# A change to a kernel

A Trainium2 kernel in Tile. Each change is traced through the code before it is run; then its result is given, and at the end why.

## The inputs

From the reference program:

~~~python
D_MODEL = 1024
BATCH = 1
SEQ = 1024
DEPTH = 1
DEC_BATCH = 1
DEC_SEQ = 1024
PAST_LEN = 128
N_MEM = 256
DA_HEADS = 4
DA_DH = D_MODEL // 16
DA_DV = 2 * DA_DH
DA_W = DA_HEADS * DA_DV
CV_W = D_MODEL // 4
CONV_K = 3
MX_HEADS = 4
MX_DH = D_MODEL // 16
MX_W = MX_HEADS * MX_DH
MIX_W = DA_W + CV_W + MX_W
QK_W = 2 * DA_HEADS * DA_DH
SPLITS = (QK_W, QK_W, DA_W, DA_W, CV_W, CV_W, CV_W, CV_W, MX_W, MX_W)
IN_W = sum(SPLITS)
ROPE_THETA = 500000.0
ROT_DIM = DA_DH // 4
Q_BLOCK = 128
ALPHA = (2 * DEPTH) ** 0.25
BETA = (8 * DEPTH) ** -0.25
LN_EPS = 1e-5
kernel_name = "hybrid_diffattn_shortconv_memxattn_encoder"
_first_inputs = setup_inputs
_narrow_inputs = setup_inputs
~~~

The reference program's inputs, by name, type and shape:

~~~text
x_prompt: float32 [1, 1024, 1024]
x_sample: float32 [1, 1024, 1024]
mem_prompt: float32 [1, 256, 1024]
mem_sample: float32 [1, 256, 1024]
in_ln_g: float32 [1024]
in_ln_b: float32 [1024]
w_in: float32 [1, 1024, 3584]
w_mem_kv: float32 [1, 1024, 512]
lam_q1: float32 [1, 64]
lam_k1: float32 [1, 64]
lam_q2: float32 [1, 64]
lam_k2: float32 [1, 64]
subln_g: float32 [1, 128]
conv_w: float32 [1, 3, 256]
w_o: float32 [1, 1024, 1024]
ln_g: float32 [1, 1024]
ln_b: float32 [1, 1024]
~~~

## The kernel

This version passes the check below. Parts that the changes do not touch are left out, as marked.

~~~python
import heapq
import math
from contextlib import ExitStack
import numpy as np
import concourse.bass as bass
import concourse.tile as tile
from concourse import mybir
from concourse.masks import make_identity
from concourse._compat import with_exitstack
F32 = mybir.dt.float32
F32R = mybir.dt.float32r
AF = mybir.ActivationFunctionType
ALU = mybir.AluOpType
AX = mybir.AxisListType
PSUM = bass.MemoryType.PSUM
DRAM = bass.MemoryType.DRAM
P = 128
D = 1024
S = 1024
HS = 512
KB = D // P
H = 4
DH = 64
NMEM = 256
ROT = 16
THETA = 500000.0
ALPHA = 2.0 ** 0.25
EPS = 1e-5
LAM_INIT = 0.8 - 0.6 * math.exp(0.0)
QSCALE = DH ** -0.5
Q0, K0, V0, G0 = 0, 512, 1024, 1536
CB, CC, CH, CG = 2048, 2304, 2560, 2816
QM, GM = 3072, 3328
MKV = 3584
SETS = (("A", 1), ("B", 1), ("N", 6), ("V", 4), ("G", 4), ("CB", 2), ("CC", 2), ("CH", 2), ("CG", 2),
        ("QM", 2), ("GM", 2), ("MK", 2), ("MV", 2))
TILE = {}
# ... lines 38 to 40 left out
NT = len(TILE)
def column_order():
    hc = np.arange(8)[:, None] * DH
    tiles = []
# ... lines 45 to 53 left out
def rope_tables():
# ... lines 55 to 57 left out
    for i, f in enumerate((np.cos, np.sin)):
        t = f(ang).astype(np.float32).T
        full = np.tile(t, (16, 1))
# ... lines 61 to 64 left out
class Flow:
    def __init__(self):
        self.t, self.n, self.due = 0.0, 0, []
    def pe(self, ns):
        self.t += ns
        while self.due and self.due[0][0] <= self.t:
            heapq.heappop(self.due)[2]()
    def after(self, ns, fn):
        done = []
        def once():
            if not done:
                done.append(True)
                fn()
        self.n += 1
        heapq.heappush(self.due, (self.t + ns, self.n, once))
        return once
    def flush(self):
        while self.due:
            self.t = max(self.t, self.due[0][0])
            heapq.heappop(self.due)[2]()
@with_exitstack
def encoder(ctx, tc, x0, x1, xt1, memt, wt, wo, cols, lam4, rope, ln_rows, y0, y1):
    nc = tc.nc
    X, Y = (x0, x1), (y0, y1)
    fl = Flow()
    after = fl.after
    ctx.enter_context(tc.manual_schedule())
    pool = ctx.enter_context(tc.tile_pool(name="sb", bufs=1))
    dram = ctx.enter_context(tc.tile_pool(name="dr", bufs=1, space=DRAM))
    psS = ctx.enter_context(tc.tile_pool(name="psS", bufs=2, space=PSUM))
    psF = ctx.enter_context(tc.tile_pool(name="psF", bufs=2, space=PSUM))
    psT = ctx.enter_context(tc.tile_pool(name="psT", bufs=1, space=PSUM))
    psO = ctx.enter_context(tc.tile_pool(name="psO", bufs=1, space=PSUM))
    BUFS = dict(wraw=2, wh=2, wl=2, raw=2, kst=3, qraw=2, qd=3, vh=2, vl=2, e0=7, e1=2, th=2, tl=2,
                ev=4, gt=2, og=2, sq=1, rb=1, xt=2, cu=1, cy=1, cs=1, small=16)
    def sb(shape, dt, tag, name):
        return pool.tile(shape, dt, tag=tag, name=name, bufs=BUFS.get(tag, 1))
    dma = nc.sync.dma_start
    V, G, A, T = nc.vector, nc.gpsimd, nc.scalar, nc.tensor
    def hi_of(out, x, scale=1.0):
        G.tensor_scalar(out, x, scale, 1.0, op0=ALU.mult, op1=ALU.mult)
    def lo_of(out, x, hi, eng=None):
        (eng or V).tensor_tensor(out, x, hi.bitcast(F32), op=ALU.subtract)
    def flat(t, offset, ap):
        return bass.AP(tensor=t.tensor, offset=t.offset + offset, ap=ap)
    const = {}
    def constants():
        ident = const["ident"] = pool.tile([P, P], F32, name="ident")
        make_identity(nc, ident)
        ones = const["ones"] = pool.tile([P, 1], F32, name="ones")
        G.memset(ones, 1.0)
        mhalf = const["mhalf"] = pool.tile([P, 8], F32, name="mhalf")
        G.memset(mhalf, -0.5)
        ccol = const["ccol"] = pool.tile([P, 32], F32, name="ccol")
        dma(ccol, cols)
        lamt = const["lamt"] = sb([P, 4, DH], F32, "rb", "lamt")
        dma(lamt, flat(lam4, 0, [[0, P], [DH, 4], [1, DH]]))
    def small_constants():
        ccol, lamt = const["ccol"], const["lamt"]
        gain = const["gain"] = pool.tile([P, 1], F32, name="gain")
        V.tensor_scalar(gain, ccol[:, 22:23], 0.5 * (1.0 - LAM_INIT), None, op0=ALU.mult)
        cwh = const["cwh"] = pool.tile([P, 2, 3], F32, name="cwh")
        V.tensor_scalar(cwh, ccol[:, 16:22].rearrange("p (j k) -> p j k", j=2), 0.5, None, op0=ALU.mult)
        lpr = sb([P, 2, DH], F32, "sq", "lpr")
        V.tensor_tensor(lpr[:, 0], lamt[:, 0], lamt[:, 1], op=ALU.mult)
        V.tensor_tensor(lpr[:, 1], lamt[:, 2], lamt[:, 3], op=ALU.mult)
        ls = pool.tile([P, 2], F32, name="ls")
        V.reduce_sum(ls, lpr, axis=AX.X)
        le = pool.tile([P, 2], F32, name="le")
        A.activation(le, ls, AF.Exp)
        lam = const["lam"] = pool.tile([P, 1], F32, name="lam")
        V.tensor_scalar(lam, le[:, 0:1], le[:, 1:2], LAM_INIT, op0=ALU.subtract, op1=ALU.add)
    def dt_(shape, name):
        return dram.tile(shape, F32, name=name)
# ... lines 139 to 146 left out
    stats = [pool.tile([P, 8, 2], F32, name=f"st{g}") for g in range(2)]
    hT = {}
    def new_hT(half):
        for k in range(KB):
            for n in "hl":
                hT[n, k, half] = sb([P, HS], F32R, f"{n}{k}_{half}", f"hT{n}{k}_{half}")
    def row_stats(g, t, xt):
        st = stats[g]
        bs = sb([P, 2, 6], F32, "small", "bs")
        for j in range(2):
            V.bn_stats(bs[:, j, :], xt[:, j * HS:(j + 1) * HS])
        mv = sb([P, 2], F32, "small", "mv")
        V.bn_aggr(mv, bs)
        ve = sb([P, 1], F32, "small", "ve")
        G.tensor_scalar(ve, mv[:, 1:2], 1.0, EPS, op0=ALU.mult, op1=ALU.add)
        G.tensor_tensor(st[:, t, 1:2], ve, const["mhalf"][:, 0:1], op=ALU.pow)
        G.tensor_scalar(st[:, t, 0:1], mv[:, 0:1], -1.0, 1.0, op0=ALU.mult, op1=ALU.mult)
    def load_x():
        xs = []
        for t in range(8):
            x = sb([P, D], F32, "e0", "x")
            dma(x, X[0][t * P:(t + 1) * P, :])
            xs.append(x)
            if t == 3:
                weights_load(("A", 0))
                weights_load(("B", 0))
            yield xs
    def norm_tile(t, x):
        row_stats(0, t, x)
        st = stats[0]
        V.tensor_scalar(x, x, st[:, t, 0:1], st[:, t, 1:2], op0=ALU.add, op1=ALU.mult)
    def norm_transpose(half, xs):
        gcol, bcol = const["ccol"][:, 0:8], const["ccol"][:, 8:16]
        new_hT(half)
        for kb in range(KB):
            pt = psF.tile([P, HS], F32, tag="f", name="pt")
            for i in range(4):
                T.transpose(pt[:, i * P:(i + 1) * P], xs[4 * half + i][:, kb * P:(kb + 1) * P], const["ident"])
            hf = sb([P, HS], F32, "ev", "hf")
            A.activation(hf, pt, AF.Identity, bias=bcol[:, kb:kb + 1], scale=gcol[:, kb:kb + 1])
            hi_of(hT["h", kb, half], hf)
            lo_of(hT["l", kb, half], hf, hT["h", kb, half])
    def stats_step(t):
        x = sb([P, D], F32, "raw", "xs")
        dma(x, X[1][t * P:(t + 1) * P, :])
        def run():
            row_stats(1, t, x)
            if t == 7:
                for i in range(2):
                    after(2000, lambda i=i: dma(flat(st_d, i * S, [[1, P], [P, 8]]), stats[1][:, :, i]))
        after(5000, run)
    def second_norm(half, gap):
        gcol, bcol = const["ccol"][:, 0:8], const["ccol"][:, 8:16]
        rows = sb([P, 2, HS], F32, "cu" if half else "cy", "strow")
        dma(rows, flat(st_d, half * HS, [[0, P], [S, 2], [1, HS]]))
        new_hT(half)
        c = slice(half * HS, half * HS + HS)
        def step(kb):
            x = sb([P, HS], F32, "xt", "xt")
            dma(x, xt1[kb * P:(kb + 1) * P, c])
            hi, lo = hT["h", kb, half], hT["l", kb, half]
            after(2300, lambda: V.tensor_tensor(x, x, rows[:, 0], op=ALU.add))
            after(3000, lambda: G.tensor_tensor(x, x, rows[:, 1], op=ALU.mult))
            after(4100, lambda: A.activation(x, x, AF.Identity, bias=bcol[:, kb:kb + 1], scale=gcol[:, kb:kb + 1]))
            after(4800, lambda: hi_of(hi, x))
            after(5400, lambda: lo_of(lo, x, hi))
        for kb in range(KB):
            after(kb * gap, lambda kb=kb: step(kb))
    raws, split = {}, {}
    def weights_load(key):
        if key not in raws:
            raw = sb([P, D], F32, "wraw", "wraw")
            dma(raw, wt[TILE[key]])
            raws[key] = raw
    def weights_split(key):
        if key not in split:
            weights_load(key)
            raw = raws.pop(key)
            wh = sb([P, D], F32R, "wh", "wh")
            wl = sb([P, D], F32R, "wl", "wl")
            hi_of(wh, raw)
            lo_of(wl, raw, wh, G)
            split[key] = wh, wl
    class Fillers:
        def __init__(self, items):
            self.items = items
            self.i = self.k = 0
            self.tiles = [(it[0], it[1]) if it[0] != "do" else None for it in items]
        def done(self):
            return self.i >= len(self.items)
        def ahead(self, i):
            out = []
            for key in self.tiles[i:]:
                if key is not None and (not out or out[-1] != key):
                    out.append(key)
                if len(out) == 3:
                    break
            return out
        def step(self):
            while not self.done() and self.items[self.i][0] == "do":
                self.items[self.i][1]()
                self.i += 1
            if self.done():
                return False
            name, j, g, half = self.items[self.i]
            key = (name, j)
            if self.k == 0:
                keys = self.ahead(self.i)
                for old in [o for o in split if o not in keys[:2]]:
                    del split[old]
                for n in keys[:2]:
                    weights_split(n)
                if len(keys) > 2:
                    weights_load(keys[2])
                self.ps = psF.tile([P, HS], F32, tag="f", name=f"p{name}")
            wh, wl = split[key]
            kb, ps = self.k, self.ps
            k = slice(kb * P, (kb + 1) * P)
            if name in ("MK", "MV"):
                hh, hl = memh[kb][:, 0], memh[kb][:, 1]
            else:
                hh, hl = hT["h", kb, half], hT["l", kb, half]
            T.matmul(ps, wh[:, k], hh, start=kb == 0, stop=False)
            T.matmul(ps, wh[:, k], hl, start=False, stop=False)
            T.matmul(ps, wl[:, k], hh, start=False, stop=kb == KB - 1)
            self.k += 1
            if self.k == KB:
                self.i += 1
                self.k = 0
                EVAC[name](ps, j, g, half)
            fl.pe(650)
            return True
        def left(self):
            return sum(KB for it in self.items[self.i:] if it[0] != "do") - self.k
    def store(dst, src, ns=1500):
        after(ns, lambda: dma(dst, src))
    rot = {}
    def evac_a(ps, j, g, half):
        cs = sb([P, 2, HS], F32, "cs", "cs")
        dma(cs, rope[half])
        t = [sb([P, HS], F32, "ev", f"rt{i}") for i in range(2)]
        V.tensor_tensor(t[0], ps, cs[:, 0], op=ALU.mult)
        V.tensor_tensor(t[1], ps, cs[:, 1], op=ALU.mult)
        rot["a"] = cs, t
    def evac_b(ps, j, g, half):
        cs, t = rot["a"]
        u = [sb([P, HS], F32, "ev", f"ru{i}") for i in range(2)]
        V.tensor_tensor(u[0], ps, cs[:, 1], op=ALU.mult)
# ... lines 295 to 300 left out
        s = sb([P, HS], F32, "ev", "qks")
        A.activation(s, ps, AF.Copy, scale=QSCALE if j < 3 else 1.0)
# ... lines 303 to 309 left out
    def evac_v(ps, j, g, half):
        s = sb([P, HS], F32, "ev", "vs")
        A.activation(s, ps, AF.Copy)
        if half == 0:
            vhl[g, j] = (sb([P, 8, P], F32R, "vh", "vh"), sb([P, 8, P], F32R, "vl", "vl"))
        vh, vl = (t[:, 4 * half:4 * half + 4, :] for t in vhl[g, j])
        def turn():
            pt = psF.tile([P, 4, P], F32, tag="f", name="pvt")
            for i in range(4):
                T.transpose(pt[:, i, :], s[:, i * P:(i + 1) * P], const["ident"])
            A.activation(vh, pt, AF.Copy)
            lo_of(vl, pt, vh)
        extra.append((fl.t + 2000, turn))
    def silu2(out, ps):
        th = sb([P, HS], F32, "ev", "tanh")
        A.activation(th, ps, AF.Tanh, scale=0.5)
        V.scalar_tensor_tensor(out, th, 1.0, ps, op0=ALU.add, op1=ALU.mult)
    def evac_gate(dst):
        def go(ps, j, g, half):
            s = sb([P, HS], F32, "ev", "gs")
            silu2(s, ps)
            store(dst[g][j, :, half * HS:half * HS + HS], s, 2500)
        return go
    def evac_qm(ps, j, g, half):
        s = sb([P, HS], F32, "ev", "qms")
        A.activation(s, ps, AF.Copy, scale=QSCALE)
        store(qm_d[g][j, :, half * HS:half * HS + HS], s)
    cv = {}
    def evac_cc(ps, j, g, half):
        s = sb([P, HS], F32, "ev", "ccs")
# ... lines 340 to 354 left out
    def evac_cb(ps, j, g, half):
        y = cv["y"][:, half * HS:half * HS + HS]
        V.tensor_tensor(y, ps, y, op=ALU.mult)
    def evac_cg(ps, j, g, half):
        s2 = sb([P, HS], F32, "ev", "s2")
        silu2(s2, ps)
        G.tensor_tensor(s2, s2, cv["y"][:, half * HS:half * HS + HS], op=ALU.mult)
        store(mix_d[g][half][4 + j], s2, 3000)
    memh = []
    def load_mem():
        for kb in range(KB):
            t = sb([P, 2, HS], F32R, "e0" if kb < 7 else "e1", "memh")
            raw = sb([P, HS], F32, "th" if kb % 2 else "tl", "mraw")
            dma(raw, memt[kb])
            hi_of(t[:, 0], raw)
            lo_of(t[:, 1], raw, t[:, 0])
            memh.append(t)
    def evac_mk(ps, j, g, half):
        s = sb([P, HS], F32, "ev", "mks")
        A.activation(s, ps, AF.Copy)
        store(km_d[j], s)
    def evac_mv(ps, j, g, half):
        s = sb([P, HS], F32, "ev", "mvs")
        A.activation(s, ps, AF.Copy)
        def turn():
            pt = psF.tile([P, 4, P], F32, tag="f", name="pmt")
            for i in range(4):
                T.transpose(pt[:, i, :], s[:, i * P:(i + 1) * P], const["ident"])
            o = sb([P, 4, P], F32, "ev", "mvo")
            A.activation(o, pt, AF.Copy)
            store(vm_d.rearrange("t p c -> p t c")[:, :, j * P:(j + 1) * P], o)
        extra.append((fl.t + 2000, turn))
    EVAC = dict(A=evac_a, B=evac_b, N=evac_n, V=evac_v, G=evac_gate(g_d), CB=evac_cb, CC=evac_cc, CH=evac_ch,
                CG=evac_cg, QM=evac_qm, GM=evac_gate(gm_d), MK=evac_mk, MV=evac_mv)
    extra = []
    def run_extra():
        while extra and extra[0][0] <= fl.t:
            extra.pop(0)[1]()
            fl.pe(440)
    class Job:
        def __init__(self, g, h, half):
            self.g, self.h, self.half = g, h, half
            self.mem = h is None
            self.tiles, self.qd, self.k, self.late = [], {}, None, []
        def load_keys(self):
            g, h = self.g, self.h
            if self.mem:
                self.kraw = sb([P, 4, NMEM], F32, "raw", "kmraw")
                for i in range(2):
                    dma(self.kraw[i * DH:(i + 1) * DH],
                        flat(km_d, g * NMEM, [[2 * NMEM, DH], [DH * 2 * NMEM, 4], [1, NMEM]]))
                self.vraw = sb([P, 2, NMEM], F32, "raw", "vmraw")
                dma(self.vraw, vm_d[2 * g:2 * g + 2].rearrange("t p c -> p t c"))
            else:
                self.kraw = []
                for c in range(2):
                    raw = sb([P, S], F32, "raw", "kraw")
                    dma(raw, flat(qk_d[g], (8 + 2 * h + c) * DH * S, [[0, 2], [S, DH], [1, S]]))
                    self.kraw.append(raw)
        def split_keys(self, c):
            if self.mem:
                if c == 0:
                    ks = sb([P, 4, NMEM], F32R, "kst", "kmst")
                    hi_of(ks, self.kraw)
                    lo_of(ks[64:128], self.kraw[64:128], ks[64:128])
                    self.k = [ks]
                else:
                    v = sb([P, 8, 2, DH], F32R, "kst", "vmst")
                    raw = self.vraw.rearrange("p t (h d) -> p (t h) d", d=DH)
                    hi_of(v[:, :, 0, :], raw)
                    lo_of(v[:, :, 1, :], raw, v[:, :, 0, :])
                    self.k.append(v)
            else:
                if c == 0:
                    self.k = []
                ks = sb([P, S], F32R, "kst", "kst")
                hi_of(ks, self.kraw[c])
                lo_of(ks[64:128, :], self.kraw[c][64:128, :], ks[64:128, :])
                self.k.append(ks)
        def load_q(self, i):
            if self.mem:
                raw = sb([P, 4, P], F32, "qraw", "qmraw")
                for r in range(2):
                    dma(raw[r * DH:(r + 1) * DH],
                        flat(qm_d[self.g], self.half * HS + i * P, [[S, DH], [DH * S, 4], [1, P]]))
            else:
                raw = sb([P, HS], F32, "qraw", "qraw")
                dma(raw, flat(qk_d[self.g], (2 * self.h + i) * DH * S + self.half * HS, [[0, 2], [S, DH], [1, HS]]))
            self.qd[i] = raw
        def split_q(self, i):
            raw = self.qd[i]
            qd = sb([P, 2] + list(raw.shape[1:]), F32R, "qd", "qd")
            hi_of(qd[:, 0], raw)
            lo_of(qd[:, 1], raw, qd[:, 0])
            self.qd[i] = qd
        def load_gates(self):
            self.gt = []
            for p in range(2 if self.mem else 1):
                gt = sb([P, HS], F32, "gt", "gt")
                src = gm_d[self.g][p] if self.mem else g_d[self.g][self.h]
                dma(gt, src[:, self.half * HS:self.half * HS + HS])
                self.gt.append(gt)
        def score(self, qt, c):
            ps = psS.tile([P, S], F32, tag="s", name="ps")
# ... lines 459 to 463 left out
                mx = sb([P, 4], F32, "small", "mxm")
                V.tensor_reduce(mx, ps.rearrange("p (h m) -> p h m", h=4), AX.X, ALU.max, negate=True)
                e = sb([P, S], F32, "e0", "em")
                sm = sb([P, 4], F32, "small", "smm")
# ... lines 468 to 470 left out
                r = sb([P, 4], F32, "small", "rm")
# ... lines 472 to 481 left out
                self.sm = sb([P, 2], F32, "small", "sm")
                self.mx = sb([P, 2], F32, "small", "mx")
# ... lines 484 to 493 left out
            if c == 1:
                e = self.e
                r = sb([P, 2], F32, "small", "r")
                def scale():
                    V.reciprocal(r, sm)
                    G.tensor_scalar(e[1], e[1], r[:, 1:2], const["lam"], op0=ALU.mult, op1=ALU.mult)
# ... lines 500 to 504 left out
        def turn(self, u):
            while self.late:
                self.late.pop(0)()
            pt = psT.tile([P, HS], F32, tag="t", name="pt")
            for i in range(4):
                T.transpose(pt[:, i * P:(i + 1) * P], self.tiles[i][:, u * P:(u + 1) * P], const["ident"])
            th = sb([P, HS], F32R, "th", "th")
            A.activation(th, pt, AF.Copy)
            tl = sb([P, HS], F32R, "tl", "tl")
            lo_of(tl, pt, th)
            self.t = th, tl
            fl.pe(440)
        def av(self, u):
            th, tl = self.t
            if self.mem:
                h, kb = u // 2, u % 2
                if kb == 0:
                    self.po = psO.tile([P, HS], F32, tag="o", name="po")
                v = self.k[1][:, kb * 4 + h].rearrange("p s d -> p (s d)")
                T.matmul(self.po, v, th, start=kb == 0, stop=False)
                T.matmul(self.po, v, tl, start=False, stop=kb == 1)
                if kb == 1:
                    self.end_mem(h)
                fl.pe(432)
            else:
                if u == 0:
                    self.po = psO.tile([P, HS], F32, tag="o", name="po")
                vh, vl = vhl[self.g, self.h]
                T.matmul(self.po, vh[:, u, :], th, start=u == 0, stop=False)
                T.matmul(self.po, vl[:, u, :], th, start=False, stop=False)
                T.matmul(self.po, vh[:, u, :], tl, start=False, stop=u == 7)
                fl.pe(648)
                if u == 7:
                    self.end_head()
        def end_mem(self, h):
            po, p, r0 = self.po, h // 2, (h % 2) * DH
            bot = sb([DH, HS], F32, "sq", "bot")
            A.activation(bot, po[DH:P, :], AF.Copy)
            if h % 2 == 0:
                self.og = sb([P, HS], F32, "og", "ogm")
# ... lines 545 to 550 left out
        def end_head(self):
            po = self.po
            self.sq = sb([P, HS], F32, "sq", "sq")
            A.activation(self.sq, po, AF.Square)
            self.og = sb([P, HS], F32, "og", "og")
            V.scalar_tensor_tensor(self.og, po, const["gain"], self.gt[0], op0=ALU.mult, op1=ALU.mult)
        def rms(self):
            if self.mem:
                return
            pr = psO.tile([P, 4], F32, tag="o", name="pr")
            for i in range(4):
                T.matmul(pr[:, i:i + 1], self.sq[:, i * P:(i + 1) * P], const["ones"], start=True, stop=True)
            ms = sb([P, 4], F32, "small", "ms")
            V.tensor_scalar(ms, pr, 1.0 / P, EPS, op0=ALU.mult, op1=ALU.add)
            rs = sb([P, 4], F32, "small", "rs")
            G.tensor_tensor(rs, ms, const["mhalf"][:, 0:4], op=ALU.pow)
            g, h, half, og = self.g, self.h, self.half, self.og
            rd = dram.tile([4, P], F32, name=f"rd{g}_{h}_{half}")
            rb = sb([P, HS], F32, "rb", "rb")
            def back():
                dma(rd.rearrange("i p -> p i"), rs)
                dma(rb, flat(rd, 0, [[0, P], [1, HS]]))
            after(1500, back)
            def fin():
                G.tensor_tensor(og, og, rb, op=ALU.mult)
                store(mix_d[g][half][h], og)
            after(8000, fin)
            fl.pe(100)
    def job_steps(prev, job, nxt):
        out = []
        def add(*fns):
            out.append([f for f in fns if f])
        def pf(fn, *a):
            return (lambda: fn(*a))
        new_head = nxt and not (nxt.g == job.g and nxt.h == job.h)
        for s in range(4):
            if job.mem:
                sc = [[pf(job.score, s, 0)]]
                if s < 3:
                    sc[0].append(pf(job.split_q, s + 1))
                    if s < 2:
                        sc[0].append(pf(job.load_q, s + 2))
            else:
                sc = [[pf(job.score, s, c)] for c in range(2)]
            if s == 1 and nxt and new_head:
                sc[0].append(nxt.load_keys)
            if s == 2 and nxt:
                sc[0].append(pf(nxt.load_q, 0))
                sc[0].append(pf(nxt.load_q, 1))
                if new_head:
                    sc[-1].append(pf(nxt.split_keys, 0))
            if s == 3:
                if nxt:
                    sc[0].append(pf(nxt.split_q, 0))
                    if new_head:
                        sc[-1].append(pf(nxt.split_keys, 1))
                    else:
                        sc[-1].append(lambda: setattr(nxt, "k", job.k))
                    if not nxt.mem:
                        sc[-1].append(pf(nxt.split_q, 1))
            av = lambda u: pf(prev.av, u) if prev else None
            tu = lambda u: pf(prev.turn, u) if prev else None
            if s == 0:
                for x in sc:
                    add(*x)
                add(tu(0))
                add(av(0), tu(1))
                add(av(1))
            elif s == 1:
                add(*sc[0])
                add(tu(2))
                add(*sc[1]) if len(sc) > 1 else None
                add(prev.load_gates if prev else None, av(2), tu(3))
                add(av(3), tu(4))
                add(av(4))
            elif s == 2:
                add(*sc[0])
                add(tu(5))
                add(*sc[1]) if len(sc) > 1 else None
                add(av(5), tu(6))
                add(av(6), tu(7))
                add(av(7))
            else:
                add(*sc[0])
                add(prev.rms if prev else None)
                add(*sc[1]) if len(sc) > 1 else None
        return [x for x in out if x]
    def run(steps, fillers, until):
        total = fillers.left() - sum(KB for it in fillers.items[until:] if it[0] != "do")
        done = 0
        for n, step in enumerate(steps):
            for fn in step:
                fn()
            while done < total * (n + 1) // len(steps):
                fillers.step()
                done += 1
                run_extra()
    W = {}
    def load_wo(n):
        for kb in range(KB):
            raw = sb([P, HS], F32, "ev", "woraw")
            dma(raw, wo[kb * P:(kb + 1) * P, n * HS:(n + 1) * HS])
            wh = sb([P, HS], F32R, f"h{kb}_{n}", f"woh{kb}_{n}")
            hi_of(wh, raw)
            wl = sb([P, HS], F32R, f"l{kb}_{n}", f"wol{kb}_{n}")
            lo_of(wl, raw, wh)
            W[kb, n] = wh, wl
    def load_rows():
        rows = []
        for i, tag in enumerate(("wh", "wl", "wh", "wl")):
            r = sb([P, D], F32, tag, f"lnrow{i}")
            dma(r, flat(ln_rows, i * D, [[0, P], [1, D]]))
            rows.append(r)
        for i in range(2):
            G.tensor_scalar(rows[i], rows[i], ALPHA, 1.0, op0=ALU.mult, op1=ALU.mult)
        W["rows"] = rows
    class Out:
        def __init__(self, g, t):
            self.g, self.t = g, t
        def load(self):
            g, t = self.g, self.t
            self.mr = sb([P, KB, P], F32, "wraw", "mraw")
            dma(self.mr, mix_d[g][t // 4].rearrange("k p c -> p k c")[:, :, (t % 4) * P:(t % 4 + 1) * P])
            self.xt = sb([P, D], F32, "raw", "xr")
            dma(self.xt, X[g][t * P:(t + 1) * P, :])
        def prepare(self):
            self.mh = sb([P, KB, P], F32R, "vh", "mixh")
            hi_of(self.mh, self.mr)
            self.ml = sb([P, KB, P], F32R, "vl", "mixl")
            lo_of(self.ml, self.mr, self.mh)
            xt, st = self.xt, stats[self.g]
            ag, ab = W["rows"][0:2]
            G.tensor_scalar(xt, xt, st[:, self.t, 0:1], st[:, self.t, 1:2], op0=ALU.add, op1=ALU.mult)
            V.tensor_tensor(xt, xt, ag, op=ALU.mult)
            G.tensor_tensor(xt, xt, ab, op=ALU.add)
        def passes(self, n, kb):
            if kb == 0:
                self.ps = psF.tile([P, HS], F32, tag="f", name="pout")
            wh, wl = W[kb, n]
            for ti, (a, b) in enumerate(((self.mh, wh), (self.mh, wl), (self.ml, wh))):
                T.matmul(self.ps, a[:, kb, :], b, start=kb == 0 and ti == 0, stop=kb == KB - 1 and ti == 2)
            if kb == KB - 1:
                c = slice(n * HS, n * HS + HS)
                V.tensor_tensor(self.xt[:, c], self.ps, self.xt[:, c], op=ALU.add)
                if n == 0:
                    self.bs = sb([P, 2, 6], F32, "small", "bso")
                V.bn_stats(self.bs[:, n, :], self.xt[:, c])
                if n == 1:
                    self.finish()
            fl.pe(650)
        def finish(self):
            lg, lb = W["rows"][2:4]
            mv = sb([P, 2], F32, "small", "mvo")
            V.bn_aggr(mv, self.bs)
            ve = sb([P, 1], F32, "small", "veo")
            G.tensor_scalar(ve, mv[:, 1:2], 1.0, EPS, op0=ALU.mult, op1=ALU.add)
            G.tensor_tensor(ve, ve, const["mhalf"][:, 0:1], op=ALU.pow)
            y = sb([P, D], F32, "e0", "yt")
            for n in range(2):
                c = slice(n * HS, n * HS + HS)
                V.scalar_tensor_tensor(y[:, c], self.xt[:, c], mv[:, 0:1], lg[:, c], op0=ALU.subtract, op1=ALU.mult)
            for n in range(2):
                c = slice(n * HS, n * HS + HS)
                V.scalar_tensor_tensor(y[:, c], y[:, c], ve, lb[:, c], op0=ALU.mult, op1=ALU.add)
                dma(Y[self.g][self.t * P:(self.t + 1) * P, c], y[:, c])
    constants()
    xs = []
    for xs in load_x():
        pass
    for t in range(4):
        norm_tile(t, xs[t])
    small_constants()
    norm_transpose(0, xs)
    def items(g, names, halves):
        return [(n.rstrip("0123456789"), int(n.lstrip("ABCGHKMNQV") or 0), g, half)
                for n in names.split() for half in halves]
    def second_half():
        for t in range(4, 8):
            norm_tile(t, xs[t])
        norm_transpose(1, xs)
    first = "A B N0 N3 V0"
    last = "QM0 QM1 GM0 GM1 G3"
    both = (0, 1)
    plan = [
        [(0, "G0 N1 N4", both)], [(0, "V1 N2 N5", both)], [(0, "G1 CC0 CH0", both)], [(0, "V2 CB0 CG0", both)],
        [(0, "G2 CC1 CH1", both)], [(0, "V3 CB1 CG1", both)], [(0, last, (0,))], [(0, last, (1,))],
        [(1, first, (0,)), (1, first, (1,))], [(1, "G0 N1", both)],
        [(1, "N4 N2", both)], [(1, "V1 N5", both)], [(1, "G1 CC0 CH0", both)], [(1, "V2 CB0 CG0", both)],
        [(1, "G2 CC1 CH1", both)], [(1, "V3 CB1 CG1", both)], [(1, last, (0,))], [(1, last, (1,))], [], [],
    ]
    its, until = [], []
    its += items(0, first, (0,)) + [("do", second_half)] + items(0, first, (1,)) + [("do", load_mem)]
    its += [("MK", 0, 0, 0), ("MK", 1, 0, 0), ("MV", 0, 0, 0), ("MV", 1, 0, 0)]
    n_first = len(its)
    for group in plan:
        for g, names, halves in group:
            its += items(g, names, halves)
        until.append(len(its))
    fillers = Fillers(its)
    jobs = [Job(g, h, half) for g in range(2) for h in (0, 1, 2, 3, None) for half in range(2)]
    while fillers.i < n_first:
        fillers.step()
        run_extra()
        if fillers.i == n_first - 3 and fillers.k == 0:
            jobs[0].load_keys()
            jobs[0].load_q(0)
            jobs[0].load_q(1)
        if fillers.i == n_first - 1 and fillers.k == 0:
            for c in range(2):
                jobs[0].split_keys(c)
                jobs[0].split_q(c)
    outs = [Out(g, t) for g in range(2) for t in range(8)]
    for n, job in enumerate(jobs):
        if n in (3, 4, 5, 6):
            for i in range(2):
# ... lines 766 to 769 left out
            load_wo(n - 17)
        if n == 18:
            load_rows()
        steps = job_steps(jobs[n - 1] if n else None, job, jobs[n + 1] if n + 1 < len(jobs) else None)
        run(steps, fillers, until[n])
    outs[0].load()
    outs[1].load()
    outs[0].prepare()
    last_job = jobs[-1]
    last_job.load_gates()
    tail = [(last_job.turn, 0)]
    for u in range(8):
        tail.append((last_job.av, u))
        if u < 7:
            tail.append((last_job.turn, u + 1))
    for i, o in enumerate(outs):
        if 0 < i < len(outs) - 1:
            outs[i + 1].load()
        for n in range(2):
            for kb in range(KB):
                if tail and kb % 2 == 0:
                    for _ in range(2):
                        if tail:
                            f, u = tail.pop(0)
                            f(u)
                o.passes(n, kb)
            if n == 0 and i + 1 < len(outs):
                outs[i + 1].prepare()
    fl.flush()
def kernel(x_prompt, x_sample, mem_prompt, mem_sample, in_ln_g, in_ln_b, w_in, w_mem_kv,
           lam_q1, lam_k1, lam_q2, lam_k2, subln_g, conv_w, w_o, ln_g, ln_b):
    import concourse.bacc as bacc
    from concourse.bass_utils import run_bass_kernel_spmd
    def a(v):
        return np.asarray(v)
    w = np.concatenate([a(w_in)[0], a(w_mem_kv)[0]], axis=1)
    wt = w[:, column_order()].reshape(KB, P, NT, P).transpose(2, 1, 0, 3).reshape(NT, P, KB * P)
    memt = np.concatenate([a(mem_prompt)[0].T, a(mem_sample)[0].T], axis=1).reshape(KB, P, 2 * NMEM)
# ... lines 808 to 820 left out
    args = [nc.dram_tensor(n, v.shape, mybir.dt.from_np(v.dtype), kind="ExternalInput").ap() for n, v in arrays.items()]
    args += [nc.dram_tensor(f"out_{i}", (S, D), F32, kind="ExternalOutput").ap() for i in range(2)]
# ... lines 823 to 827 left out
~~~

## The check

Each version is built for the chip and then run in the instruction-level simulator with its race detector on. The run must end, and the outputs must be finite and agree with the reference within bounds. A version can fail by a data race, a semaphore race, a deadlock, NaN or inf, wrong values, a read of memory that it has not written, or a refusal by the build. The simulator fills memory that was never written with NaN and refuses most reads of bytes that still belong to an earlier tile. Tile gives a tile its slot at its first write; tiles of one tag take their slots in the order in which the code first writes them, while other ready work may be reordered; a deadlock over slots is found when the kernel is built. The race detector takes semaphore waits and drains, with what follows from them, as order. Queue order serves between TensorE's matmuls and transposes, except in the row-tile case below; on another engine it does not order a compute instruction's write after an earlier compute instruction's read, whatever the distance. It also counts as data races, when nothing orders them, two engines on one PSUM bank and 32-partition quadrant, reads included; two matmuls from different row tiles of one tiling mode into one bank and quadrant; and two Pool instructions in which different Q7 cores both read or both write the same 16 partitions, the cores being counted from each operand's start partition. A wait on an engine's compute instruction covers its earlier compute instructions. Most reads of SBUF or PSUM bytes last written under another tensor's name are refused, padding included.

## Change 1, to the kernel above

~~~diff
--- before.py
+++ after.py
@@ -92,11 +92,11 @@
     pool = ctx.enter_context(tc.tile_pool(name="sb", bufs=1))
     dram = ctx.enter_context(tc.tile_pool(name="dr", bufs=1, space=DRAM))
     psS = ctx.enter_context(tc.tile_pool(name="psS", bufs=2, space=PSUM))
-    psF = ctx.enter_context(tc.tile_pool(name="psF", bufs=2, space=PSUM))
+    psF = ctx.enter_context(tc.tile_pool(name="psF", bufs=1, space=PSUM))
     psT = ctx.enter_context(tc.tile_pool(name="psT", bufs=1, space=PSUM))
     psO = ctx.enter_context(tc.tile_pool(name="psO", bufs=1, space=PSUM))
-    BUFS = dict(wraw=2, wh=2, wl=2, raw=2, kst=3, qraw=2, qd=3, vh=2, vl=2, e0=7, e1=2, th=2, tl=2,
-                ev=4, gt=2, og=2, sq=1, rb=1, xt=2, cu=1, cy=1, cs=1, small=16)
+    BUFS = dict(wraw=2, wh=2, wl=2, raw=2, kst=3, qraw=2, qd=3, vh=2, vl=2, e0=8, e1=2, th=2, tl=2,
+                ev=4, gt=2, og=2, sq=1, rb=1, xt=2, cu=1, cy=1, small=16)
     def sb(shape, dt, tag, name):
         return pool.tile(shape, dt, tag=tag, name=name, bufs=BUFS.get(tag, 1))
     dma = nc.sync.dma_start
@@ -161,31 +161,24 @@
         G.tensor_scalar(ve, mv[:, 1:2], 1.0, EPS, op0=ALU.mult, op1=ALU.add)
         G.tensor_tensor(st[:, t, 1:2], ve, const["mhalf"][:, 0:1], op=ALU.pow)
         G.tensor_scalar(st[:, t, 0:1], mv[:, 0:1], -1.0, 1.0, op0=ALU.mult, op1=ALU.mult)
-    def load_x():
-        xs = []
-        for t in range(8):
-            x = sb([P, D], F32, "e0", "x")
-            dma(x, X[0][t * P:(t + 1) * P, :])
-            xs.append(x)
-            if t == 3:
-                weights_load(("A", 0))
-                weights_load(("B", 0))
-            yield xs
-    def norm_tile(t, x):
-        row_stats(0, t, x)
+    xs = []
+    def load_x(t):
+        xs.append(sb([P, D], F32, ("kst", "kst", "kst", "qd", "qd", "qd", "e1", "e1")[t], "x"))
+        dma(xs[t], X[0][t * P:(t + 1) * P, :])
+    def norm_tile(t):
+        row_stats(0, t, xs[t])
         st = stats[0]
-        V.tensor_scalar(x, x, st[:, t, 0:1], st[:, t, 1:2], op0=ALU.add, op1=ALU.mult)
-    def norm_transpose(half, xs):
+        V.tensor_scalar(xs[t], xs[t], st[:, t, 0:1], st[:, t, 1:2], op0=ALU.add, op1=ALU.mult)
+    def norm_transpose(half, kb):
         gcol, bcol = const["ccol"][:, 0:8], const["ccol"][:, 8:16]
-        new_hT(half)
-        for kb in range(KB):
-            pt = psF.tile([P, HS], F32, tag="f", name="pt")
-            for i in range(4):
-                T.transpose(pt[:, i * P:(i + 1) * P], xs[4 * half + i][:, kb * P:(kb + 1) * P], const["ident"])
-            hf = sb([P, HS], F32, "ev", "hf")
-            A.activation(hf, pt, AF.Identity, bias=bcol[:, kb:kb + 1], scale=gcol[:, kb:kb + 1])
-            hi_of(hT["h", kb, half], hf)
-            lo_of(hT["l", kb, half], hf, hT["h", kb, half])
+        pt = psT.tile([P, HS], F32, tag="t", name="pt")
+        for i in range(4):
+            T.transpose(pt[:, i * P:(i + 1) * P], xs[4 * half + i][:, kb * P:(kb + 1) * P], const["ident"])
+        hf = sb([P, HS], F32, "ev", "hf")
+        A.activation(hf, pt, AF.Identity, bias=bcol[:, kb:kb + 1], scale=gcol[:, kb:kb + 1])
+        hi_of(hT["h", kb, half], hf)
+        lo_of(hT["l", kb, half], hf, hT["h", kb, half])
+        fl.pe(440)
     def stats_step(t):
         x = sb([P, D], F32, "raw", "xs")
         dma(x, X[1][t * P:(t + 1) * P, :])
@@ -230,8 +223,8 @@
     class Fillers:
         def __init__(self, items):
             self.items = items
-            self.i = self.k = 0
-            self.tiles = [(it[0], it[1]) if it[0] != "do" else None for it in items]
+            self.i = self.k = self.bank = 0
+            self.tiles = [(it[0], it[1]) if it[0] not in ("do", "out") else None for it in items]
         def done(self):
             return self.i >= len(self.items)
         def ahead(self, i):
@@ -249,6 +242,13 @@
             if self.done():
                 return False
             name, j, g, half = self.items[self.i]
+            if name == "out":
+                outs[8 * g + j].passes(half, self.k)
+                self.k += 1
+                if self.k == KB:
+                    self.i += 1
+                    self.k = 0
+                return True
             key = (name, j)
             if self.k == 0:
                 keys = self.ahead(self.i)
@@ -258,7 +258,7 @@
                     weights_split(n)
                 if len(keys) > 2:
                     weights_load(keys[2])
-                self.ps = psF.tile([P, HS], F32, tag="f", name=f"p{name}")
+                self.ps = self.next_bank(f"p{name}")
             wh, wl = split[key]
             kb, ps = self.k, self.ps
             k = slice(kb * P, (kb + 1) * P)
@@ -276,13 +276,18 @@
                 EVAC[name](ps, j, g, half)
             fl.pe(650)
             return True
+        def next_bank(self, name):
+            self.bank ^= 1
+            return psF.tile([P, HS], F32, tag=f"f{self.bank}", name=name)
+        def side_bank(self, shape, name):
+            return psF.tile(shape, F32, tag=f"f{self.bank ^ 1}", name=name)
         def left(self):
             return sum(KB for it in self.items[self.i:] if it[0] != "do") - self.k
     def store(dst, src, ns=1500):
         after(ns, lambda: dma(dst, src))
     rot = {}
     def evac_a(ps, j, g, half):
-        cs = sb([P, 2, HS], F32, "cs", "cs")
+        cs = sb([P, 2, HS], F32, "raw", "cs")
         dma(cs, rope[half])
         t = [sb([P, HS], F32, "ev", f"rt{i}") for i in range(2)]
         V.tensor_tensor(t[0], ps, cs[:, 0], op=ALU.mult)
@@ -314,11 +319,12 @@
             vhl[g, j] = (sb([P, 8, P], F32R, "vh", "vh"), sb([P, 8, P], F32R, "vl", "vl"))
         vh, vl = (t[:, 4 * half:4 * half + 4, :] for t in vhl[g, j])
         def turn():
-            pt = psF.tile([P, 4, P], F32, tag="f", name="pvt")
+            pt = fillers.side_bank([P, 4, P], "pvt")
             for i in range(4):
                 T.transpose(pt[:, i, :], s[:, i * P:(i + 1) * P], const["ident"])
             A.activation(vh, pt, AF.Copy)
             lo_of(vl, pt, vh)
+            fl.pe(440)
         extra.append((fl.t + 2000, turn))
     def silu2(out, ps):
         th = sb([P, HS], F32, "ev", "tanh")
@@ -361,14 +367,15 @@
         G.tensor_tensor(s2, s2, cv["y"][:, half * HS:half * HS + HS], op=ALU.mult)
         store(mix_d[g][half][4 + j], s2, 3000)
     memh = []
-    def load_mem():
-        for kb in range(KB):
-            t = sb([P, 2, HS], F32R, "e0" if kb < 7 else "e1", "memh")
-            raw = sb([P, HS], F32, "th" if kb % 2 else "tl", "mraw")
-            dma(raw, memt[kb])
-            hi_of(t[:, 0], raw)
-            lo_of(t[:, 1], raw, t[:, 0])
-            memh.append(t)
+    def load_mem(kb):
+        raw = sb([P, HS], F32, ("th", "tl", "og", "gt")[kb % 4], "mraw")
+        dma(raw, memt[kb])
+        memh.append([sb([P, 2, HS], F32R, "e0", "memh"), raw])
+    def split_mem(kb):
+        t, raw = memh[kb]
+        A.activation(t[:, 0], raw, AF.Copy)
+        lo_of(t[:, 1], raw, t[:, 0])
+        memh[kb] = t
     def evac_mk(ps, j, g, half):
         s = sb([P, HS], F32, "ev", "mks")
         A.activation(s, ps, AF.Copy)
@@ -377,20 +384,22 @@
         s = sb([P, HS], F32, "ev", "mvs")
         A.activation(s, ps, AF.Copy)
         def turn():
-            pt = psF.tile([P, 4, P], F32, tag="f", name="pmt")
+            pt = fillers.side_bank([P, 4, P], "pmt")
             for i in range(4):
                 T.transpose(pt[:, i, :], s[:, i * P:(i + 1) * P], const["ident"])
             o = sb([P, 4, P], F32, "ev", "mvo")
             A.activation(o, pt, AF.Copy)
+            fl.pe(440)
             store(vm_d.rearrange("t p c -> p t c")[:, :, j * P:(j + 1) * P], o)
         extra.append((fl.t + 2000, turn))
     EVAC = dict(A=evac_a, B=evac_b, N=evac_n, V=evac_v, G=evac_gate(g_d), CB=evac_cb, CC=evac_cc, CH=evac_ch,
                 CG=evac_cg, QM=evac_qm, GM=evac_gate(gm_d), MK=evac_mk, MV=evac_mv)
     extra = []
     def run_extra():
-        while extra and extra[0][0] <= fl.t:
-            extra.pop(0)[1]()
-            fl.pe(440)
+        while extra and min(extra, key=lambda x: x[0])[0] <= fl.t:
+            nxt = min(extra, key=lambda x: x[0])
+            extra.remove(nxt)
+            nxt[1]()
     class Job:
         def __init__(self, g, h, half):
             self.g, self.h, self.half = g, h, half
@@ -557,7 +566,7 @@
         def rms(self):
             if self.mem:
                 return
-            pr = psO.tile([P, 4], F32, tag="o", name="pr")
+            pr = fillers.side_bank([P, 4], "pr")
             for i in range(4):
                 T.matmul(pr[:, i:i + 1], self.sq[:, i * P:(i + 1) * P], const["ones"], start=True, stop=True)
             ms = sb([P, 4], F32, "small", "ms")
@@ -576,64 +585,52 @@
                 store(mix_d[g][half][h], og)
             after(8000, fin)
             fl.pe(100)
-    def job_steps(prev, job, nxt):
+    def job_steps(job, before, nxt):
+        prev, prev2 = before
         out = []
         def add(*fns):
             out.append([f for f in fns if f])
         def pf(fn, *a):
-            return (lambda: fn(*a))
+            return lambda: fn(*a)
+        def av(j, u):
+            return pf(j.av, u) if j else None
+        def tu(u):
+            return pf(prev.turn, u) if prev else None
         new_head = nxt and not (nxt.g == job.g and nxt.h == job.h)
         for s in range(4):
             if job.mem:
-                sc = [[pf(job.score, s, 0)]]
+                sc = [[pf(job.score, s, 0)], []]
                 if s < 3:
-                    sc[0].append(pf(job.split_q, s + 1))
+                    sc[1].append(pf(job.split_q, s + 1))
                     if s < 2:
-                        sc[0].append(pf(job.load_q, s + 2))
+                        sc[1].append(pf(job.load_q, s + 2))
             else:
                 sc = [[pf(job.score, s, c)] for c in range(2)]
-            if s == 1 and nxt and new_head:
-                sc[0].append(nxt.load_keys)
+            if s == 1:
+                if prev:
+                    sc[0].append(prev.load_gates)
+                if nxt and new_head:
+                    sc[0].append(nxt.load_keys)
             if s == 2 and nxt:
-                sc[0].append(pf(nxt.load_q, 0))
-                sc[0].append(pf(nxt.load_q, 1))
+                sc[1].append(pf(nxt.load_q, 0))
+                sc[1].append(pf(nxt.load_q, 1))
                 if new_head:
-                    sc[-1].append(pf(nxt.split_keys, 0))
-            if s == 3:
-                if nxt:
-                    sc[0].append(pf(nxt.split_q, 0))
-                    if new_head:
-                        sc[-1].append(pf(nxt.split_keys, 1))
-                    else:
-                        sc[-1].append(lambda: setattr(nxt, "k", job.k))
-                    if not nxt.mem:
-                        sc[-1].append(pf(nxt.split_q, 1))
-            av = lambda u: pf(prev.av, u) if prev else None
-            tu = lambda u: pf(prev.turn, u) if prev else None
+                    sc[1].append(pf(nxt.split_keys, 0))
+            if s == 3 and nxt:
+                sc[0].append(pf(nxt.split_q, 0))
+                if new_head:
+                    sc[1].append(pf(nxt.split_keys, 1))
+                else:
+                    sc[1].append(lambda: setattr(nxt, "k", job.k))
+                if not nxt.mem:
+                    sc[1].append(pf(nxt.split_q, 1))
+            add(*sc[0])
             if s == 0:
-                for x in sc:
-                    add(*x)
-                add(tu(0))
-                add(av(0), tu(1))
-                add(av(1))
-            elif s == 1:
-                add(*sc[0])
-                add(tu(2))
-                add(*sc[1]) if len(sc) > 1 else None
-                add(prev.load_gates if prev else None, av(2), tu(3))
-                add(av(3), tu(4))
-                add(av(4))
-            elif s == 2:
-                add(*sc[0])
-                add(tu(5))
-                add(*sc[1]) if len(sc) > 1 else None
-                add(av(5), tu(6))
-                add(av(6), tu(7))
-                add(av(7))
+                add(av(prev2, 7), tu(0))
             else:
-                add(*sc[0])
-                add(prev.rms if prev else None)
-                add(*sc[1]) if len(sc) > 1 else None
+                add(av(prev, 2 * s - 1), tu(2 * s))
+            add(*sc[1])
+            add(pf(prev2.rms) if prev2 and s == 0 else None, av(prev, 2 * s), tu(2 * s + 1))
         return [x for x in out if x]
     def run(steps, fillers, until):
         total = fillers.left() - sum(KB for it in fillers.items[until:] if it[0] != "do")
@@ -666,7 +663,7 @@
         W["rows"] = rows
     class Out:
         def __init__(self, g, t):
-            self.g, self.t = g, t
+            self.g, self.t, self.next = g, t, None
         def load(self):
             g, t = self.g, self.t
             self.mr = sb([P, KB, P], F32, "wraw", "mraw")
@@ -685,7 +682,11 @@
             G.tensor_tensor(xt, xt, ab, op=ALU.add)
         def passes(self, n, kb):
             if kb == 0:
-                self.ps = psF.tile([P, HS], F32, tag="f", name="pout")
+                self.ps = fillers.next_bank("pout")
+                if n == 1 and self.next:
+                    self.next.prepare()
+                if n == 0 and self.next and (self.g or self.t):
+                    self.next.load()
             wh, wl = W[kb, n]
             for ti, (a, b) in enumerate(((self.mh, wh), (self.mh, wl), (self.ml, wh))):
                 T.matmul(self.ps, a[:, kb, :], b, start=kb == 0 and ti == 0, stop=kb == KB - 1 and ti == 2)
@@ -713,21 +714,9 @@
                 c = slice(n * HS, n * HS + HS)
                 V.scalar_tensor_tensor(y[:, c], y[:, c], ve, lb[:, c], op0=ALU.mult, op1=ALU.add)
                 dma(Y[self.g][self.t * P:(self.t + 1) * P, c], y[:, c])
-    constants()
-    xs = []
-    for xs in load_x():
-        pass
-    for t in range(4):
-        norm_tile(t, xs[t])
-    small_constants()
-    norm_transpose(0, xs)
     def items(g, names, halves):
         return [(n.rstrip("0123456789"), int(n.lstrip("ABCGHKMNQV") or 0), g, half)
                 for n in names.split() for half in halves]
-    def second_half():
-        for t in range(4, 8):
-            norm_tile(t, xs[t])
-        norm_transpose(1, xs)
     first = "A B N0 N3 V0"
     last = "QM0 QM1 GM0 GM1 G3"
     both = (0, 1)
@@ -736,30 +725,60 @@
         [(0, "G2 CC1 CH1", both)], [(0, "V3 CB1 CG1", both)], [(0, last, (0,))], [(0, last, (1,))],
         [(1, first, (0,)), (1, first, (1,))], [(1, "G0 N1", both)],
         [(1, "N4 N2", both)], [(1, "V1 N5", both)], [(1, "G1 CC0 CH0", both)], [(1, "V2 CB0 CG0", both)],
-        [(1, "G2 CC1 CH1", both)], [(1, "V3 CB1 CG1", both)], [(1, last, (0,))], [(1, last, (1,))], [], [],
+        [(1, "G2 CC1 CH1", both)], [(1, "V3 CB1 CG1", both)], [(1, last, (0,))], [(1, last, (1,))],
     ]
-    its, until = [], []
-    its += items(0, first, (0,)) + [("do", second_half)] + items(0, first, (1,)) + [("do", load_mem)]
-    its += [("MK", 0, 0, 0), ("MK", 1, 0, 0), ("MV", 0, 0, 0), ("MV", 1, 0, 0)]
+    its = [("MK", 0, 0, 0), ("MK", 1, 0, 0), ("MV", 0, 0, 0), ("MV", 1, 0, 0)]
+    its += items(0, first, (0,)) + items(0, first, (1,))
     n_first = len(its)
+    until = []
     for group in plan:
         for g, names, halves in group:
             its += items(g, names, halves)
         until.append(len(its))
+    for g in range(2):
+        for t in range(8):
+            its += [("out", t, g, n) for n in range(2)]
+    until += [until[-1] + 2, until[-1] + 4]
     fillers = Fillers(its)
     jobs = [Job(g, h, half) for g in range(2) for h in (0, 1, 2, 3, None) for half in range(2)]
+    outs = [Out(g, t) for g in range(2) for t in range(8)]
+    for a, b in zip(outs, outs[1:]):
+        a.next = b
+    weights_load(("MK", 0))
+    constants()
+    for kb in range(KB):
+        load_mem(kb)
+    for t in range(4):
+        load_x(t)
+    weights_load(("MK", 1))
+    weights_split(("MK", 0))
+    for kb in range(KB):
+        split_mem(kb)
+    new_hT(0)
+    new_hT(1)
+    for t in range(4):
+        norm_tile(t)
+    small_constants()
+    for t in range(4):
+        extra.append((500 + 1500 * t, lambda t=t: load_x(4 + t)))
+    for kb in range(KB):
+        extra.append((10500 + 900 * kb, lambda kb=kb: norm_transpose(0, kb)))
+    for t in range(4):
+        extra.append((20000 + 1500 * t, lambda t=t: norm_tile(4 + t)))
+    for kb in range(KB):
+        extra.append((32000 + 1800 * kb, lambda kb=kb: norm_transpose(1, kb)))
     while fillers.i < n_first:
         fillers.step()
         run_extra()
-        if fillers.i == n_first - 3 and fillers.k == 0:
+        if fillers.k == 0 and fillers.i == n_first - 3:
             jobs[0].load_keys()
             jobs[0].load_q(0)
             jobs[0].load_q(1)
-        if fillers.i == n_first - 1 and fillers.k == 0:
+        if fillers.k == 0 and fillers.i == n_first - 1:
             for c in range(2):
                 jobs[0].split_keys(c)
                 jobs[0].split_q(c)
-    outs = [Out(g, t) for g in range(2) for t in range(8)]
+    before = [None, None]
     for n, job in enumerate(jobs):
         if n in (3, 4, 5, 6):
             for i in range(2):
@@ -770,31 +789,24 @@
             load_wo(n - 17)
         if n == 18:
             load_rows()
-        steps = job_steps(jobs[n - 1] if n else None, job, jobs[n + 1] if n + 1 < len(jobs) else None)
-        run(steps, fillers, until[n])
-    outs[0].load()
-    outs[1].load()
-    outs[0].prepare()
+            outs[0].load()
+            outs[1].load()
+            outs[0].prepare()
+        run(job_steps(job, before, jobs[n + 1] if n + 1 < len(jobs) else None), fillers, until[n])
+        before = [job, before[0]]
     last_job = jobs[-1]
     last_job.load_gates()
-    tail = [(last_job.turn, 0)]
+    last_job.turn(0)
     for u in range(8):
-        tail.append((last_job.av, u))
+        for k in range(5):
+            fillers.step()
+        if u == 0:
+            before[1].av(7)
+        last_job.av(u)
         if u < 7:
-            tail.append((last_job.turn, u + 1))
-    for i, o in enumerate(outs):
-        if 0 < i < len(outs) - 1:
-            outs[i + 1].load()
-        for n in range(2):
-            for kb in range(KB):
-                if tail and kb % 2 == 0:
-                    for _ in range(2):
-                        if tail:
-                            f, u = tail.pop(0)
-                            f(u)
-                o.passes(n, kb)
-            if n == 0 and i + 1 < len(outs):
-                outs[i + 1].prepare()
+            last_job.turn(u + 1)
+    while not fillers.done():
+        fillers.step()
     fl.flush()
 def kernel(x_prompt, x_sample, mem_prompt, mem_sample, in_ln_g, in_ln_b, w_in, w_mem_kv,
            lam_q1, lam_k1, lam_q2, lam_k2, subln_g, conv_w, w_o, ln_g, ln_b):
~~~

### Trace

1. Hunks in order.
- `psF` goes to bufs=1, later with tags `f0` and `f1`. `e0` goes from 7 to 8 slots and the `cs` tag goes.
- `load_x` and `norm_tile` work per tile, with x in `kst`, `qd`, `e1`. `norm_transpose` works per kb in `psT`.
- `Fillers` gains `out` items, `next_bank` and `side_bank`. `evac_a` takes `cs` from tag `raw`.
- V and MV turns and `rms` use `side_bank`.
- `load_mem` is split in two, with raws in `th`, `tl`, `og`, `gt`. `run_extra` pops by earliest time.
- `job_steps` has 16 entries and delays `av(7)` and `rms` by one job.
- `Out.passes` itself calls `next.prepare` and `next.load`.
- `its` starts with MK and MV, and `n_first` changes. `out` items run inside jobs 18 and 19. The tail is rewritten.

2. Space. A `cs` slot of 2·512·4 = 4096 bytes leaves and one `e0` slot of 4096 bytes arrives, so SBUF is unchanged. PSUM: `psS` 2 × 2 banks, `psT` 1, `psO` 1, `f0` and `f1` one each, total 8. The Trainium skill's PSUM page gives 8 banks. This closes.

3. Could `side_bank` overwrite an open group? `next_bank` flips `self.bank` at k == 0, and `side_bank` takes `self.bank ^ 1`, whose group ended with `EVAC[name](...)` already issued. The following item waits for the side tile's reader. For `pr`, four matmuls of one column each carry `start=True`, in disjoint columns that never accumulate across matmuls. The bits cleared belong to no open group. This closes.

4. Are `hT` tiles written before use? Four MK/MV items take 4·8·650 = 20800 ns of `fl.t`, and `norm_transpose(0, 7)` is due at 10500+6300 = 16800. A of half 0 comes after it. Half 1 starts after 9 items, at least 46800, and the last transpose is due at 32000+12600 = 44600. Loads of x4 to x7 are due from 500 to 5000, their norms from 20000 to 24500. This closes.

5. Memory keys: `load_mem` issues eight DMAs, two each into `th`, `tl`, `og`, `gt`, each with two slots. `memh` takes all eight `e0` slots and ScalarE writes `t[:, 0]` before VectorE reads it. The copy is SBUF to SBUF, a legal operand pair. This closes.

6. `raw` for `cs`: job 8 holds A and B of g = 1. The key tiles for job 8 are split in job 7 at s = 2 and 3, and the next `load_keys` is in job 9 at s = 1. Both slots are free. The stats tiles of jobs 3 and 5 are read 5000 ns later. Four entries at 48/16 = 3 fillers make 12·650 = 7800 ns before `load_keys`. This closes.

7. When does job 0 load its keys? `its` now is 0-3 MK0 MK1 MV0 MV1, 4-8 first half 0, 9 A, 10 B, 11 N0, 12 N3, 13 V0 of half 1; `n_first` = 14. `fillers.i == n_first - 3` is i = 11, just after `evac_b` of half 1. `load_keys` issues at once `flat(qk_d[g], (8 + 2 * h + c) * DH * S, [[0, 2], [S, DH], [1, S]])`, with all 1024 columns. Before the change `n_first` was 16 and i = 13 lay behind both halves of `first`.

8. Who writes columns 512-1023 of the key rows? `column_order` and part of `evac_n` are left out, but `QSCALE if j < 3 else 1.0` makes N3 a key tile. The other key N tiles, N4 and N5, come later still, so whichever holds head 0's unrotated key dimensions, half 1 is not computed at i = 11. The DMA reads bytes without an earlier writer; a later store only becomes a write after that read. So at run time key bytes are unwritten, on every schedule that keeps the traced dependencies. That is a certain fault at simulation, if the build gets there.

9. Now slot lifetimes at the end. `vh` and `vl` have two slots. Order of first writes: vhl[1,2], vhl[1,3], outs[0] mixh, outs[1] mixh. vhl[1,2] is last read by job 15's `av(7)`, in job 17 at s = 0, so `outs[0].prepare()` before job 18's run finds that slot.

10. When is outs[1] prepared? Job 18 has `until` two items further: 16 filler steps over 16 entries, one each. After entry 8 the ninth filler is `passes(1, 0)` of outs[0], where `if n == 1 and self.next: self.next.prepare()` issues `hi_of(self.mh, self.mr)` on the Pool queue into tag `vh`.

11. Is a `vh` slot free there? Holder one is outs[0].mh, read until `passes(1, 7)` after entry 15. Holder two is vhl[1,3]: job 17's `av` runs through job 18, and `av(prev2, 7)` runs in job 19 entry 1. Both last readers are issued later than this write. Before the change no `prepare` ran until all jobs had been issued, and the last job's `av` reads `self.k[1]`, not `vh`.

12. Can the Pool queue simply sit until one is released? Behind that `hi_of` on Pool comes `split_q(3)` of job 18 at entry 10, whose `hi_of(qd[:, 0], raw)` feeds `score(3, 0)` at entry 12 (its body is partly left out, but the split queries are what it multiplies). TensorE issues `score(3, 0)` before `passes(1, 7)` of outs[0] and before job 17's `av(7)`. The cycle: Pool `hi_of(mh)` waits for a release by TensorE; on TensorE that release is issued behind score(3); score(3) waits for Pool work behind `hi_of(mh)`. The code runs under `tc.manual_schedule()`, so queues in issue order close it. If Pool work were reordered freely, `split_q(3)` could pass and mixh0 would be released in time.

13. Do the earlier V tiles meet the same trap with the delayed `av(7)`? In job 3, V2 half 0 ends after filler 8 (entry 2), its turn later, while job 1's `av(7)` is in entry 1. Job 5 and job 13 are alike; job 11 needs vhl[0,3], released in job 9. Those close, and only step 11 stands.

14. Weighing. Two faults are found: the slot cycle over `vh`/`vl` in job 18, and the premature key load. The key load is certain if the program runs, as a read of unwritten DRAM or as NaN. The slot cycle depends on issue order being kept, which the manual schedule suggests, and it is met at build, ahead of any simulation. The forecast is a deadlock over the `vh` slots, with the unwritten key read as the next candidate.

Verdict before the run: it deadlocks (chance of passing: 3 in 100).

### Result

The version deadlocked.

~~~text
DeadlockException: Deadlock detected!
Tile mixh_8851 (needed by I-8852, InstTensorScalarPtr from kernel.py::105) is waiting for a slot of tag 'vh' of pool 'sb' (bufs=2); all of that tag's slots are held by mixh_8669, vh_7410.
Tile qmraw_8888 (needed by I-8889, InstDMACopy from kernel.py::447) is waiting for a slot of tag 'qraw' of pool 'sb' (bufs=2); all of that tag's slots are held by qmraw_8807, qmraw_8885.
If the tiles on a line above must be live at the same time, raise bufs= for their tag or give some of them another tag.
  line 835, in kernel: with tile.TileContext(nc) as tc:
~~~

## Trying a fix

Steps 10 to 12 found it: `mixh_8851` is `outs[1]`'s, `mixh_8669` `outs[0]`'s, and `vh_7410` head 3's tile, read until job 17's `av(7)`. `qmraw_8888` on `qraw` only waits behind the stopped `split_q(3)`. Steps 7 and 8's early key load is mended too.

~~~diff
--- before.py
+++ after.py
@@ -684,5 +684,5 @@
             if kb == 0:
                 self.ps = fillers.next_bank("pout")
-                if n == 1 and self.next:
+                if n == 1 and self.next and (self.g or self.t):
                     self.next.prepare()
                 if n == 0 and self.next and (self.g or self.t):
@@ -771,12 +771,12 @@
         fillers.step()
         run_extra()
-        if fillers.k == 0 and fillers.i == n_first - 3:
+        if fillers.k == 4 and fillers.i == n_first - 1:
+            fl.flush()
             jobs[0].load_keys()
             jobs[0].load_q(0)
             jobs[0].load_q(1)
-        if fillers.k == 0 and fillers.i == n_first - 1:
-            for c in range(2):
-                jobs[0].split_keys(c)
-                jobs[0].split_q(c)
+    for c in range(2):
+        jobs[0].split_keys(c)
+        jobs[0].split_q(c)
     before = [None, None]
     for n, job in enumerate(jobs):
@@ -793,8 +793,9 @@
             outs[1].load()
             outs[0].prepare()
+        if n == 19:
+            outs[1].prepare()
         run(job_steps(job, before, jobs[n + 1] if n + 1 < len(jobs) else None), fillers, until[n])
         before = [job, before[0]]
     last_job = jobs[-1]
-    last_job.load_gates()
     last_job.turn(0)
     for u in range(8):
@@ -803,4 +804,5 @@
         if u == 0:
             before[1].av(7)
+            last_job.load_gates()
         last_job.av(u)
         if u < 7:
~~~

At the start of job 19 every pass of `outs[0]` is issued, so `mixh` and `mixl` find a slot; `outs[2]` follows job 17's `av(7)`. The key stores are issued before the load, and the gates now wait for no later reader. No slot or bank is added. The remaining risk is a fault in job 19, the tail or left-out lines that the deadlock hid, such as a race or an early read. Chance of passing: 77 in 100.

The patched version passed the check.

The run confirms that the deadlock is gone and that none follows in job 19 or the tail; the patched version was not run on a chip. The patch cures the fault and gives up preparing `outs[1]` during job 18. The key-load and gate hunks were not tested alone. That `evac_n` queues key stores through `after` is a guess at left-out lines.

## Why change 1 failed

The deciding rule is that a tile takes its slot at its first write, and a tag's tiles do so in code order; it is stated with the check. In this build the work of `split_q(3)` behind the blocked write did not pass it: the message shows `qmraw_8807`, which it reads, still held. Before the change, `outs[0].prepare()` and every later `prepare` ran only after all jobs had been issued.

On a chip. The build stops while the instructions are being ordered, so no program exists and nothing reaches a chip.

The trace in hindsight. The forecast was right. Step 11 decided it and step 12 closed the cycle. The last sentence of step 12 is false: free order on Pool alone would not have been enough. `lo_of(self.ml, self.mr, self.mh)` on VectorE waits for the same `mh`, and behind it in that queue stands the `lo_of(tl, pt, th)` of `turn(4)`, which `av(4)` needs before `passes(1, 7)`.

The 16 entries of step 1 do not hold for every job: empty entries are dropped, so job 0 has 8 and job 19 has 15. Job 18 has 16.

Step 3 is incomplete: its `EVAC[name](...)` does not cover `out` items, whose reader is the VectorE add in `passes`. Step 13 omits job 15, which closes like job 13, and job 8, whose V0 needs vhl[0,2], released in job 7.

Steps 7 and 8 name a second fault that no run has shown by itself. Which rows N3 fills rests on the left-out `column_order` and `evac_n`, so "certain" in step 8 leans on them. In the patched version `n_first` is still 14. The load comes at i = 13, k = 4, after N3 of half 1, and behind `fl.flush()`, which issues whatever `after` still holds.

To carry over. When a tile's first write is moved earlier, or a last reader is delayed, list each slot's holder at that write. Check that no releasing instruction waits, directly or through another queue, for the blocked write or for work held behind it.
